# A change to a kernel

A Trainium2 kernel in raw Bass. Each change is traced through the code before it is run; then its result is given, and at the end why.

## The inputs

From the reference program:

~~~python
D_MODEL = 1024
BATCH = 1
SEQ = 256
DEPTH = 1
CONV_CH = D_MODEL
CONV_WIDTH = 31
N_HEADS = 16
HEAD_DIM = 64
ATTN_DIM = N_HEADS * HEAD_DIM
DILATION_GROUPS = ((128, 1), (512, 4), (2048, 16))
ATTN_BLOCK = 128
D_FF = 2816
FFN_CONV_WIDTH = 3
EPS = 1e-6
SPLITS = (2 * CONV_CH, 2 * CONV_CH + ATTN_DIM, 2 * CONV_CH + 2 * ATTN_DIM, 2 * CONV_CH + 3 * ATTN_DIM)
IN_COLS = 2 * CONV_CH + 3 * ATTN_DIM + 2 * D_MODEL
MLA_HEADS = 8
MLA_NOPE_DIM = 64
MLA_ROPE_DIM = 32
MLA_QK_DIM = MLA_NOPE_DIM + MLA_ROPE_DIM
MLA_V_DIM = 64
MLA_WIDTH = MLA_HEADS * MLA_V_DIM
MLA_Q_RANK = 384
MLA_KV_RANK = 256
ROPE_THETA = 10000.0
Q_BLOCK = 128
GLA_HEADS = 4
GLA_DV = D_MODEL // 2
GLA_DK = GLA_DV // 2
GLA_HEAD_K = GLA_DK // GLA_HEADS
GLA_HEAD_V = GLA_DV // GLA_HEADS
GLA_GATE_RANK = 16
GLA_GATE_TAU = 16.0
GLA_CHUNK = 64
D_FF_2 = -(-8 * D_MODEL // (3 * 256)) * 256
NORM_EPS = 1e-6
D_IN = sum(IN_SIZES)
_drawn_inputs = setup_inputs
def setup_inputs(seed=0):
    out = dict(first_inputs(seed))
    for name, value in second_inputs(seed + 1).items():
        if name != "x":
            out[name + "_2"] = value
    return out
def setup_inputs(seed=0):
    import zlib
    import numpy as np
    out = dict(_drawn_inputs(seed))
    spreads = {}
    factors = {'gate_b': 8.0,
     'conv_b': 2.963,
     'q_norm_g': 3.24,
     'k_norm_g': 2.852,
     'ffn_conv_b': 3.359,
     'ln_mix_2': 4.66,
     'mla_norm_cq_2': 8.0,
     'mla_norm_ckv_2': 8.0,
     'gla_b_gate_2': 5.179,
     'gla_norm_2': 8.0,
     'ln_ffn_2': 13.862,
     'final_norm_2': 8.072}
    for name, (base, spread) in spreads.items():
        noise = np.random.default_rng([zlib.crc32(name.encode()), seed]).standard_normal(out[name].shape)
        drawn = base * np.exp(spread * noise) if base else spread * noise
        out[name] = __import__('jax').numpy.asarray(drawn.astype(out[name].dtype))
    for name, factor in factors.items():
        out[name] = (out[name] * factor).astype(out[name].dtype)
    return out
~~~

## The kernel

This version passes the check below. Parts that the changes do not touch are left out, as marked.

~~~python
from contextlib import ExitStack
import numpy as np
import concourse.bass as bass
from concourse import mybir
F32 = mybir.dt.float32
F32R = mybir.dt.float32r
I32 = mybir.dt.int32
ALU = mybir.AluOpType
ACT = mybir.ActivationFunctionType
P = 128
S = 256
D = 1024
KD = D // P
FT = 22
# ... lines 15 to 35 left out
def stream_jobs():
# ... lines 37 to 49 left out
    for i in range(KD):
        add(("ao", i), "w_attn_out", rng(i * P), KD)
# ... lines 52 to 72 left out
        add(("qn", i), "mla_w_uq_2", rng(192 * i, 64) + rng(192 * i + 96, 64), 3)
    for i in range(2):
        add(("qr", i), "mla_w_uq_2", sum((rng(96 * (4 * i + h) + 64, 32) for h in range(4)), []), 3)
        add(("qrs", i), "mla_w_uq_2",
            sum((rng(96 * (4 * i + h) + 80, 16) + rng(96 * (4 * i + h) + 64, 16) for h in range(4)), []), 3)
    for i in range(4):
        add(("kn", i), "mla_w_ukv_2", rng(256 * i, 64) + rng(256 * i + 128, 64), 2)
    add(("mv", 0), "mla_w_ukv_2", sum((rng(128 * h + 64, 64) for h in range(MH)), []), 2)
    for i in range(4):
        add(("og", i), "w_in_2", rng(1712 + i * P), KD)
    for i in range(16):
        add(("g2", i), "w_in_2", rng(2224 + i * P), KD)
    for i in range(KD):
        add(("go", i), "gla_w_o_2", rng(i * P), 4)
    for i in range(KD):
        add(("mo", i), "mla_w_o_2", rng(i * P), 4)
    for i in range(KD):
        add(("wo2", i), "w_out_2", rng(i * P), KD)
    for i in range(FT):
        add(("fg", i), "ffn_w_gate_2", rng(i * P), KD)
        add(("fu", i), "ffn_w_up_2", rng(i * P), KD)
    for i in range(KD):
        add(("fd", i), "ffn_w_down_2", rng(i * P), FT)
    return jobs
def place_jobs():
    at, out = 0, []
    for key, name, cols, kt in stream_jobs():
        w = len(cols) // P
        at += -at % w
        out.append((key, name, cols, kt, at))
        at += kt * w
    return out, -(-at // CB)
VECS = [("norm1_g", 8), ("gate_b", 16), ("conv_b", 8), ("conv_norm_g", 8), ("qg", 1), ("kg", 1),
        ("norm2_g", 8), ("ffn_conv_b", 44), ("ln_mix_2", 8), ("mla_norm_cq_2", 3), ("mla_norm_ckv_2", 2),
        ("gla_b_gate_2", 2), ("gla_norm_2", 1), ("ln_ffn_2", 8), ("final_norm_2", 8),
        ("conv_w", 31 * 8), ("ffn_conv_w", 3 * 44), ("inv", 1), ("sgn", 1), ("eps", 1), ("one", 1), ("sel", P)]
def vec_at():
    at, out = 0, {}
    for n, w in VECS:
        out[n] = at
        at += w
    return out, at
BEHIND = (("uv", 1), ("ckv", 0), ("fu", 1))
def milestones():
    placed, _ = place_jobs()
    where, final = {}, {}
    for key, _, cols, kt, at in placed:
        w = len(cols) // P
        where[key] = (kt, at, w)
        for k in range(kt):
            final[(at + k * w) // CB] = (key, k)
    n, ends, used, blocks = 0, {}, {}, {}
    for key, (kt, at, w) in where.items():
        for k in range(kt):
            c = (at + k * w) // CB
            if final[c] == (key, k) or k == kt - 1 or key in BEHIND:
                n += 1
                blocks[key, k] = n
                if final[c] == (key, k):
                    used[c] = n
        ends[key] = n
    return where, ends, used, blocks
CONV_V = (0, 2, 3, 5, 7)
CONV_G = (1, 4, 6)
CONV_END = 56
def conv_plan():
    beside = [{}, {}]
    done = []
    chains = [[], []]
    owed = [0.0, 0.0]
    def some(n, side, count, c):
        out = beside[n].setdefault(c, [])
        was = len(out)
        while count > 0 and chains[n]:
            for ch in chains[n][:side]:
                out.append((ch[0], ch[1]))
                ch[1] += 1
                if ch[1] == 31:
                    chains[n].remove(ch)
                    done.append((ch[0], c))
# ... lines 153 to 161 stand in the diff
            chains[i in CONV_G].append([i, 0])
    for n, side in enumerate((2, 1)):
        some(n, side, 1000, CONV_END + 1)
    return beside[0], beside[1], done
NORMS = {"n1": (8, 0, 0), "cs": (8, 1, 0), "n2": (8, 0, 1), "mix": (8, 1, 0), "cq": (3, 0, 1), "ckv": (2, 1, 0),
         "ffn": (8, 0, 0), "fin": (8, 1, 1)}
SQ_AT = {"cq": 0, "ckv": 2}
NT_AT = {"cq": 3, "ckv": 0}
def norm_counts():
    steps = {"sq": lambda k, n: n, "add": lambda k, n: max(n - 2, 0), "sum": lambda k, n: 1, "rms": lambda k, n: 1,
             "nt": lambda k, n: n * (k not in ("cs", "fin")), "nhi": lambda k, n: n * (k not in ("cs", "fin")),
             "nlv": lambda k, n: (n + 1) // 2 * (k not in ("cs", "fin")),
             "nlg": lambda k, n: n // 2 * (k not in ("cs", "fin")),
             "xgh": lambda k, n: n * (k in ("n2", "mix", "ffn")), "xgl": lambda k, n: n * (k in ("n2", "mix", "ffn"))}
    out = {}
    for what, step in steps.items():
        total, out[what] = 0, {}
        for k, (n, _, _) in NORMS.items():
            out[what][k] = total
            total += step(k, n)
    return out
def sq_slot(inst, i):
    return SQ_AT.get(inst, 0) + (0 if inst == "ckv" else (i - 1) % NSQ)
def nt_slot(inst, i):
    return (NT_AT.get(inst, 0) + i) % NSQ
GLA_AFTER = {("qn", 2): 1, ("qrs", 0): 2, ("kn", 1): 3, ("mv", 0): 4, ("og", 0): 5, ("og", 1): 6, ("og", 2): 7,
             ("og", 3): 8, ("g2", 0): 9, ("g2", 1): 10, ("g2", 2): 11, ("g2", 3): 12, ("g2", 4): 13, ("g2", 5): 14,
             ("g2", 6): 15}
def attention_fills(heads, jobs):
    left, out = list(jobs), []
    for n in range(heads + 5):
        many = 1 + (len(left) > heads + 5 - n)
        out.append(left[:many])
        left = left[many:]
    return out
def two_blocks(nc, ws, x, vecs, pos, w_gate2, tabs, masks, out):
    V, NV = vec_at()
    _, n_chunks = place_jobs()
    WHERE, ENDS, USED, BLOCKS = milestones()
    TAPS_V, TAPS_G, CONV_DONE = conv_plan()
    CONV_ORDER = [i for i, _ in CONV_DONE]
    def first_chunk(key):
        return WHERE[key][1] // CB
    def last_chunk(key):
        kt, at, w = WHERE[key]
        return (at + kt * w - 1) // CB
    def ahead(c):
        return min(2 if c == 0 else c + AHEAD, n_chunks - 1)
    with ExitStack() as st:
        def sem(name):
            return st.enter_context(nc.semaphore(name))
        def sb(c, name, shape, dt=F32):
            return c.enter_context(nc.sbuf_tensor(name, shape, dt))
        px = [st.enter_context(nc.psum_tensor(f"px{i}", [P, 512], F32)) for i in range(8)]
        raw = sb(st, "raw", [P, NRAW, CW])
        whi = sb(st, "whi", [P, NSL, CW], F32R)
        wlo = sb(st, "wlo", [P, NSL, CW], F32R)
        X = sb(st, "X", [P, KD, S])
        hx = sb(st, "hx", [P, KD, 2, S], F32R)
        vc = sb(st, "vc", [P, NV])
        hb = sb(st, "hb", [P, 16])
        cw5 = sb(st, "cw5", [P, 31 * 8])
        qg8 = sb(st, "qg8", [P, 1])
        cg5 = sb(st, "cg5", [P, 8])
        ones = sb(st, "ones", [P, P])
        bd = sb(st, "bd", [P, P])
        ident = sb(st, "ident", [P, P])
        rope = sb(st, "rope", [P, 4, S])
        wg2 = sb(st, "wg2", [80, S])
        caus = sb(st, "caus", [P, S])
        rst = sb(st, "rst", [P, 2, 512])
        sq = sb(st, "sq", [P, NSQ, S])
        sqa = sb(st, "sqa", [P, 2, S])
        with ExitStack() as c:
            Q = sb(c, "Q", [P, KD, S])
            K = sb(c, "K", [P, KD, S])
            VT = sb(c, "VT", [P, 2, D])
            GA = sb(c, "GA", [P, KD, S])
            GB = sb(c, "GB", [P, KD, S])
            CI = sb(c, "CI", [P, KD, S + 30])
# ... lines 242 to 303 left out
        HX, AX, FX, AX2 = pairs(hx, KD), pairs(ax, KD), pairs(fx, FT), pairs(ax2, 4)
# ... lines 305 to 340 left out
        ACC = {i: px[3][:, S * (n % 2):S * (n % 2) + S] for n, i in enumerate(CONV_V)}
        TAP = {}
        for s_, plan in ((s_tapv, TAPS_V), (s_tapg, TAPS_G)):
            n = 0
            for c in sorted(plan):
                for i, j in plan[c]:
                    n += s_ is s_tapv or j > 0
                    TAP[i, j] = (s_, n)
# ... lines 349 to 371 left out
        def _(e):
            uses, turn, seen = [0] * 8, {}, [-1]
            JOBS, SMALL, VALUES, LINEAR = (0, 1, 2, 3), (4, 5, 6), (7,), (4, 5, 6, 7)
            FEW = (0, 1, 2)
# ... lines 376 to 384 left out
            def job(key, xs, ready=None, rings=None):
                kt, at_, w = WHERE[key]
                rings = rings or (JOBS, JOBS)
                banks = [take((key, t), rings[t]) for t in range(1 if w == 1 else 2)]
                for k in range(kt):
                    if ready:
                        ready(k)
                    c, o = (at_ + k * w) // CB, (at_ + k * w) % CB * P
                    if c != seen[0]:
                        seen[0] = c
                        e.wait_ge(*LOW[c])
                    H, L = whi[:, c % NSL, o:o + w * P], wlo[:, c % NSL, o:o + w * P]
                    xh, xl = xs[k]
                    first, end = k == 0, k == kt - 1
                    if w == 1:
                        b = banks[0]
                        e.matmul(b[:, 0:S], H, xh, start=first, stop=False)
                        e.matmul(b[:, 0:S], H, xl, start=False, stop=False)
                        m = e.matmul(b[:, 0:S], L, xh, start=False, stop=end)
                    else:
                        for t in range(2):
                            b, ts = banks[t], slice(t * P, t * P + P)
                            e.matmul(b[:, :], xh[:, ts], H, start=first, stop=False)
                            e.matmul(b[:, :], xh[:, ts], L, start=False, stop=False)
                            m = e.matmul(b[:, :], xl[:, ts], H, start=False, stop=end)
                    if (key, k) in BLOCKS:
                        m.then_inc(s_mm, 1)
            def sums(inst, ring=SMALL):
                n, half, _ = NORMS[inst]
                b = take(("sum", inst), ring)
                e.wait_ge(s_con, 1)
                if n > 2:
                    e.wait_ge(s_add, FROM["add"][inst] + n - 2)
                else:
                    e.wait_ge(s_sq, FROM["sq"][inst] + 1)
                e.matmul(b[:, 0:S], ones[:, :], sqa[:, half, :], start=True, stop=False, skip_group_check=True)
                e.wait_ge(s_sq, FROM["sq"][inst] + n)
                e.matmul(b[:, 0:S], ones[:, :], sq[:, sq_slot(inst, n - 1), :], start=False, stop=True,
                         skip_group_check=True).then_inc(s_sum, 1)
            def normed(inst):
                def ready(k):
                    if k % 2:
                        e.wait_ge(s_nlg, FROM["nlg"][inst] + k // 2 + 1)
                    else:
                        e.wait_ge(s_nlv, FROM["nlv"][inst] + k // 2 + 1)
                return ready
            def scores(a, h, parts):
                b = take(("sc", a, h), SMALL)
                n = 2 * len(parts)
                i = 0
                for q_, k_ in parts:
                    for o_, x_, y_ in ((b[:, 0:S], q_[:, P:S], k_[:, 0:S]), (b[:, S:S + P], q_[:, 0:P], k_[:, 0:P])):
                        i += 1
                        m = e.matmul(o_, x_, y_, start=(i == 1), stop=(i >= n - 1), skip_group_check=True)
                m.then_inc(s_sc[a], 1)
            def turn_probs(a, h, sP_):
                j = h % 3
                b = take(("tr", a, h), SMALL)
                e.wait_ge(s_nrm[a], h + 1)
                e.wait_ge(s_con, 6)
                e.transpose(b[:, 0:P], sP_[:, j, S:384], ident[:, :])
                e.transpose(b[:, P:S], sP_[:, j, 0:P], ident[:, :])
                e.transpose(b[:, S:384], sP_[:, j, P:S], ident[:, :]).then_inc(s_tr[a], 1)
            pair = {}
            def values(a, h, vt, sT_):
                j, o = h % 2, 64 * (h % 2)
                if h % 2 == 0:
                    pair[0] = take(("pv", a, h // 2), VALUES)
                b = pair[0]
                e.wait_ge(*BANK["tr", a, h])
                e.matmul(b[o:o + 64, 0:S], vt[:, 0, 64 * h:64 * h + 64], sT_[:, j, 0:S], start=True, stop=False,
                         skip_group_check=True)
                e.matmul(b[o:o + 64, P:S], vt[:, 1, 64 * h:64 * h + 64], sT_[:, j, S:384], start=False, stop=True,
                         skip_group_check=True).then_inc(s_pv[a], 1)
            def head_sums(m):
                b = take(("hs", m), SMALL)
                e.wait_ge(s_hsq, m + 1)
                e.wait_ge(s_con, 5)
                e.matmul(b[:, 0:S], bd[:, :], hsq[:, m % 3, :], start=True, stop=True).then_inc(s_hsum, 1)
            sums("n1")
            for i in range(KD):
                job(("ag", i), HX, normed("n1") if i == 0 else None, rings=(FEW,))
                job(("av", i), HX, rings=(FEW,))
            for n in range(2):
                job(("v", n), HX, rings=(FEW, SMALL))
            def qkg(m):
                job(QKG[m], HX, rings=(FEW,))
                if 0 <= m - 2 < 16:
                    head_sums(m - 2)
            for m in range(10):
                qkg(m)
            for n in range(NH + 5):
                if n < NH:
                    o, j = 64 * (n % 2), n // 2
                    e.wait_ge(s_hsc, 2 * j + 2)
                    if n == 0:
                        for key in (("v", 0), ("v", 1)):
                            for t in range(2):
                                e.wait_ge(*BANK[key, t])
                    scores(0, n, [(Q[o:o + 64, j, :], K[o:o + 64, j, :])])
                for m in FILL1[n]:
                    qkg(m)
                if 0 <= n - 5 < NH:
                    values(0, n - 5, VT, sT)
                if 0 <= n - 4 < NH:
# ... lines 490 to 498 stand in the diff
                e.wait_ge(s_clo, k + 1)
            for i in range(KD):
                job(("co", i), HX, conv_out if i == 0 else None)
            def mixed(k):
                e.wait_ge(s_mixh[0], k + 1)
                e.wait_ge(s_mixl[0], k + 1)
            for i in range(KD):
                job(("wo", i), AX, mixed if i == 0 else None)
            def gained(inst):
                def ready(k):
                    e.wait_ge(s_xgl, FROM["xgl"][inst] + k + 1)
                return ready
            def ffn(f):
                kg, ku, kdn, inst, _, _, after, _ = FFNS[f]
                job((kg, 0), HX, gained(inst))
                sums(inst)
                job((ku, 0), HX)
                job((kg, 1), HX)
                job((ku, 1), HX)
                for i in range(2, FT):
                    job((kg, i), HX, normed(inst) if i == 2 else None)
                    job((ku, i), HX)
                def gated(k):
                    if k < FT - 2:
                        e.wait_ge(s_flg[f], k + 1)
                    else:
                        e.wait_ge(s_flv[f], k - FT + 3)
                for i in range(KD):
                    job((kdn, i), FX, gated if i == 0 else None)
            ffn(0)
            job(("cq", 0), HX, gained("mix"))
            sums("mix")
            job(("cq", 1), HX)
            job(("cq", 2), HX)
            job(("ckv", 0), HX)
            job(("ckv", 1), HX, normed("mix"))
            sums("cq")
            job(("kr", 0), HX)
            sums("ckv")
            job(("gq", 0), HX)
            b = take("dl", SMALL)
            e.wait_ge(s_glr, 1)
            e.wait_ge(s_wg2, 16)
            e.matmul(b[:, 0:S], wg2[64:80, 0:P], glr[64:80, :], start=True, stop=True, skip_group_check=True)
            e.matmul(b[:, S:2 * S], wg2[64:80, P:2 * P], glr[64:80, :], start=False, stop=True,
                     skip_group_check=True).then_inc(s_dl, 1)
            b = take("rk", SMALL)
            e.wait_ge(*BANK[("kr", 0), 0])
            e.matmul(b[:, 0:S], vc[0:64, V["sel"]:V["sel"] + P], glr[0:64, :], start=True, stop=True).then_inc(s_rk, 1)
            for key in (("gq", 1), ("gk", 0), ("gk", 1), ("gv", 0)):
                job(key, HX)
            def products(n):
                if n == 0:
                    q_, k_ = gq, gk
                else:
                    q_, k_ = QL[n % 2], KL[n % 2]
                bs = [take(("pr", n, par), LINEAR) for par in range(2)]
                if n == 0:
                    for key in (("gq", 0), ("gq", 1), ("gk", 0), ("gk", 1)):
                        e.wait_ge(*BANK[key, 0])
                else:
                    e.wait_ge(s_ql, n)
                    e.wait_ge(s_kl, n)
                for par in range(2):
                    o = 64 * par
                    for i in range(4):
                        p_, t = i // 2, i % 2
                        m = e.matmul(bs[par][:, i * P:i * P + P], k_[o:o + 64, p_, t * P:t * P + P],
                                     q_[o:o + 64, p_, t * P:t * P + P], start=(i == 0), stop=True, skip_group_check=True)
                m.then_inc(s_pr, 1)
            def turn_keys():
                b = take("tk", LINEAR)
                e.wait_ge(s_dk, 1)
                for t in range(2):
                    for p_ in range(2):
                        m = e.transpose(b[:, t * S + p_ * P:t * S + p_ * P + P], KL[1][:, p_, t * P:t * P + P], ident[:, :])
                m.then_inc(s_tk, 1)
            def chunk_sums():
                bs = [take(("cu", ci), LINEAR) for ci in range(3)]
                e.wait_ge(*BANK["tk"])
# ... lines 579 to 627 left out
            for i in range(4):
                job(("qn", i), CX[0:3], ready if i == 0 else None)
                linear(("qn", i))
            for i in range(2):
                job(("qr", i), CX[0:3])
                job(("qrs", i), CX[0:3])
                linear(("qrs", i))
            ready = normed("ckv")
            for i in range(4):
                job(("kn", i), CX[3:5], ready if i == 0 else None)
                linear(("kn", i))
            job(("mv", 0), CX[3:5])
            linear(("mv", 0))
            for i in range(4):
                job(("og", i), HX)
                linear(("og", i))
            def late(key):
# ... lines 645 to 647 left out
                job(key, CX[0:4] if key[0] == "go" else HX)
# ... lines 649 to 672 left out
            for i in range(KD):
                job(("mo", i), AX2, heads2_out if i == 0 else None)
# ... lines 675 to 677 left out
            for i in range(KD):
                job(("wo2", i), MX, mixed2 if i == 0 else None)
# ... lines 680 to 682 left out
        def _(e):
# ... lines 684 to 734 left out
            def products(c):
                for i, j in TAPS_G.get(c, ()):
# ... lines 737 to 742 left out
                    else:
                        if j > 4:
                            e.wait_ge(*TAP[i, j - 4])
                        elif i != CONV_G[0]:
                            e.wait_ge(*TAP[CONV_G[CONV_G.index(i) - 1], 30])
# ... lines 748 to 751 left out
            def conv_square(c):
                for n, i in conv_squares.get(c, ()):
                    e.wait_ge(*TAP[i, 30])
# ... lines 755 to 837 left out
            for i in range(KD):
                beside(("ao", i))
# ... lines 840 to 845 left out
                elif i == 2:
                    conv_square(CONV_END + 2)
                    e.wait_ge(*TAP[CONV_ORDER[-1], 30])
# ... lines 849 to 862 left out
            for i in range(KD):
                beside(("co", i))
                split_high(0, i, GA, ax[:, i, 0, :], ENDS["ao", 7])
# ... lines 866 to 1090 left out
        def _(e):
# ... lines 1092 to 1139 left out
            def taps(c):
                for i, j in TAPS_V.get(c, ()):
                    a, w = CI[:, i, j:j + S], cw5[:, j * 8 + i:j * 8 + i + 1]
                    if j == 0:
# ... lines 1144 to 1146 left out
                        if i in CONV_V[2:]:
                            e.wait_ge(*TAP[CONV_V[CONV_V.index(i) - 2], 30])
                        e.tensor_scalar(ACC[i], a, w, vec("conv_b", i), ALU.mult, ALU.add).then_inc(s_tapv, 1)
                    else:
                        e.wait_ge(*TAP[i, j - 1])
# ... lines 1152 to 1218 left out
            for i in range(KD):
                beside(("ao", i))
# ... lines 1221 to 1226 left out
                e.wait_ge(s_mm, ENDS["ao", i])
                e.wait_ge(*BANK[("g", 8 + i), 0])
                e.scalar_tensor_tensor(out=GB[:, i, :], in0=GB[:, i, :], scalar=1.0, in1=px_of[("ao", i), 0][:, 0:S],
                                       op0=ALU.add, op1=ALU.mult).then_inc(BANK[("ao", i), 0][0], 1)
# ... lines 1231 to 1246 left out
            for i in range(KD):
                beside(("co", i))
                e.wait_ge(*BANK[("g", i), 0])
                mix(0, ("co", i), i, GA, GB, ("ao", i))
# ... lines 1251 to 1549 left out
        def _(e):
# ... lines 1551 to 1590 left out
            def taps(c):
                for i, j in TAPS_G.get(c, ()):
                    if j:
                        e.wait_ge(s_prod, PROD[i, j])
                        if j > 1:
                            e.wait_ge(*TAP[i, j - 1])
# ... lines 1597 to 1626 left out
            beside(("ao", 0))
# ... lines 1628 to 1632 left out
            for i in range(1, KD):
                beside(("ao", i))
# ... lines 1635 to 1640 left out
            for i in range(KD):
                split_low(0, i, GA, ax[:, i, 1, :], ax[:, i, 0, :], ENDS["ao", 7])
# ... lines 1643 to 1807 left out
~~~

## The check

Each version is built for the chip and then run in the instruction-level simulator with its race detector on. The run must end, and the outputs must be finite and agree with the reference within bounds. A version can fail by a data race, a semaphore race, a deadlock, NaN or inf, wrong values, a read of memory that it has not written, or a refusal by the build. The simulator fills memory that was never written with NaN and refuses most reads of bytes that still belong to an earlier tile.

## Change 1, to the kernel above

~~~diff
--- before.py
+++ after.py
@@ -153,9 +153,10 @@
                 count -= 1
         return len(out) - was
     for c in range(CONV_END + 1):
-        quota = (2.8, 2.0 if c < 24 else 1.7)
+        quota = (2.9, 2.0 if c < 24 else 1.7)
         for n, side in enumerate((2, 1)):
-            owed[n] += quota[n]
+            if chains[n]:
+                owed[n] += quota[n]
             owed[n] -= some(n, side, int(owed[n]), c)
         if c < 16 and c % 2:
             i = c // 2
@@ -490,9 +491,10 @@
                     turn_probs(0, n - 4, sP)
             def heads_out(k):
                 e.wait_ge(*BANK["pv", 0, k])
-            e.wait_ge(*TAP[CONV_V[-1], 30])
-            for i in range(KD):
-                job(("ao", i), AX, heads_out if i == 0 else None)
+            for i in range(KD):
+                if i == 2:
+                    e.wait_ge(*TAP[CONV_V[-1], 30])
+                job(("ao", i), AX, heads_out if i == 0 else None, rings=(FEW,) if i < 2 else None)
                 if i == 2:
                     sums("cs")
             def conv_out(k):
~~~

### Trace

1. The diff, hunk by hunk.
 - `conv_plan`: the Vector quota goes from 2.8 to 2.9. `owed[n]` grows only while `chains[n]` is non-empty. This changes `TAPS_V`, `TAPS_G`, `CONV_DONE`, `CONV_ORDER`, and so the step at which taps, products and squares stand.
 - PE stream: the wait on `TAP[CONV_V[-1], 30]` moves from before `("ao", 0)` to before `("ao", 2)`. `ao` 0 and 1 take `rings=(FEW,)`, banks px[0..2]. Later ones keep `JOBS`, px[0..3].

2. Chain arrivals. Chain i is appended at the end of c = 2i+1: V chains 0, 2, 3, 5, 7 are available from c = 2, 6, 8, 12, 16, and G chains 1, 4, 6 from c = 4, 10, 14. Could a tap now come before its input? Old V credit at c is 2.8(c+1), new is 2.9(c-1). The new one is smaller for every c up to 56. G loses 2.0 x 4 = 8 credits. Neither queue's cumulative tap count runs ahead of the old plan, and no chain gets a tap before it is appended.

3. Does V finish? There are 155 taps. Chain 0 alone gets int(11.6) = 11 by c = 5, so the list does not empty before chain 2 comes. A middle point: chain 0 ends near c = 19 at about 51 taps, with chain 2 at 20. The last chain, 7, ends when 2.9m reaches 155, m = 54, c = 55. The old plan reached 2.8 x 56 = 156.8, also at c = 55. Nothing spills to `CONV_END + 1`.

4. Does G finish? There are 93 taps. c = 4..23 gives 40. Then 1.7 x 31 = 52.7 gives 92 at c = 54, and 1.7 x 32 = 54.4 covers 93 at c = 55. The old plan had 48 by c = 23 and needed 27 more steps, ending at c = 50. G taps now stand at c = 51..55, but still within the range.

5. Completion order. At c = 55 the loop takes n = 0 first, so `done` ends with 7, then 6. `CONV_ORDER[-1]` becomes 6, on `s_tapg`. Does the Scalar wait on it miss chain 7? `conv_square` waits `TAP[i, 30]` for each i it squares, so chain 7's square has its own wait if it is in `conv_squares`. The table's construction and the final square are left out. It is evidently built from the plan, which already mixed V and G ends.

6. Product ring. At c = 4 the old plan had 10 owed G taps at once; the new one has 2. Products with j > 4 wait `TAP[i, j - 4]`, and the first ones of a chain wait the previous chain's tap 30. These follow chain order and do not depend on c. Could c = 51..55 make Scalar and GpSimd wait on each other? Scalar issues a step's products and GpSimd its taps under the same c, at most 2 a step there. The surrounding lines are left out; no printed line shows a cycle.

7. Accumulators. `ACC` alternates halves of px[3]. A chain's j = 0 waits for tap 30 of the V chain two before it. At most the two oldest chains run, and 0, 2, 3, 5, 7 end in that order, so 3 follows 0 and 5 follows 2. This closes.

8. PE against px[3]. The Trainium skill's PSUM page makes a PE write beside a Vector access in one bank and quadrant a collision, even at other columns. `ao` 0 and 1 have w = 1, so `rings[0]` is `FEW` and they touch only px[0..2]. `ao` 2 is the first job that may take px[3], and the wait precedes its `take`. Chain 5 ends near c = 48, before chain 7, on the same queue with per-tap waits. The bank is quiet.

9. Bank turnover between `FEW` and `JOBS`. If `ao` 2 lands on a bank of `ao` 0, it needs Vector's `then_inc(BANK[("ao", i), 0][0], 1)`. That instruction needs only `s_mm` and the `g` bank, both earlier in PE order. The body of `take` is left out, but px[0..2] were shared by rings already and releases count per bank.

10. Deadlock on the moved wait. Vector places tap 30 of chain 7 at c = 55, before the work whose result is `ao` 2. Moving the wait later only relaxes PE. `sums("cs")` still comes after it.

11. Data read by `ao` 0 and 1: `AX`, guarded by `heads_out` at i = 0. Vector's write of `GB` is in `ao` order and not in px[3]. `ax` is rewritten only after `ENDS["ao", 7]`.

12. Forecast. The riskiest new access is the early `ao` matmuls while `ACC` is live in px[3]; `rings=(FEW,) if i < 2` together with the wait at i == 2 closes it. What remains is the omitted handling of squares for two chains ending at c = 55. No printed line fails, so a pass is expected.

Verdict before the run: it passes the check (chance of passing: 77 in 100).

### Result

The version passed the check. It also gave the right result on a Trainium2 chip.

## Why change 1 passed

A near version deadlocked:

~~~text
DeadlockException: Deadlock detected!
simulate(): machine quiescent with 7 timeline(s) still parked — deadlock:
  Core 0: PE waits for DVE, DVE waits for PE.
  Core 0: PE is stuck at I-1701 (EventSemaphore, just before kernel.py:402): s_tapv (Sem139) is 153 and must be >= 155. DVE I-10733 (TensorScalarPtr, kernel.py:1153) would add 1, but comes 2 instructions after I-10730, where DVE is stuck; 1 more instruction would add to it.
  Core 0: DVE is stuck at I-10730 (EventSemaphore, just before kernel.py:1230): s_mm (Sem118) is 56 and must be >= 57. PE I-1733 (Matmult, kernel.py:404) would add 1, but comes 25 instructions after I-1701, where PE is stuck; 261 more instructions would add to it.
[cut]
~~~

From that version to this one:

~~~diff
--- before.py
+++ after.py
@@ -154,5 +154,5 @@
         return len(out) - was
     for c in range(CONV_END + 1):
-        quota = (2.8, 2.0 if c < 24 else 1.7)
+        quota = (2.9, 2.0 if c < 24 else 1.7)
         for n, side in enumerate((2, 1)):
             if chains[n]:
@@ -492,7 +492,8 @@
             def heads_out(k):
                 e.wait_ge(*BANK["pv", 0, k])
-            e.wait_ge(*TAP[CONV_V[-1], 30])
-            for i in range(KD):
-                job(("ao", i), AX, heads_out if i == 0 else None)
+            for i in range(KD):
+                if i == 2:
+                    e.wait_ge(*TAP[CONV_V[-1], 30])
+                job(("ao", i), AX, heads_out if i == 0 else None, rings=(FEW,) if i < 2 else None)
                 if i == 2:
                     sums("cs")
~~~

The riskiest point is the end of the Vector tap plan. With the guard `if chains[n]:`, credit starts at c = 2, when chain 0 is available. At 2.9 the cumulative credit is 153.7 at c = 54 and 156.6 at c = 55, so all 155 taps are placed by `CONV_END`. With the same guard and 2.8, the near version had 55 earning steps, c = 2 to 56: at most 154 credits, short of 155. The rest fell to `some(n, side, 1000, CONV_END + 1)`. Its message shows `s_tapv` at 153, so two taps were left; the 154th credit was likely lost to rounding under `int`.

Those taps stood on DVE behind the wait for `s_mm` 57, the `("ao", 0)` job. PE stood at `e.wait_ge(*TAP[CONV_V[-1], 30])`, before that job. That is the cycle.

The new version breaks it twice: the plan ends in time, and PE issues `ao` 0 and 1 before the wait. `rings=(FEW,)` keeps those two jobs in px[0..2], away from `ACC` in px[3]. The Trainium skill's PSUM page makes a PE write beside a Vector access in one bank and quadrant a collision, whatever the columns. The rule against the cycle comes from the code and the message. Each of the two edits alone: not run.

The trace in hindsight. Steps 3, 8 and 10 decided it: 2.9 × 54 = 156.6 covers 155 taps at c = 55, and the wait still precedes the first job that may use px[3]. The recounts hold: G has 40 taps by c = 23 and all 93 at c = 55; chain 6 closes `done` after chain 7. The trace did not name the spill behind `ao` 0, the hazard which the guard creates at 2.8, though step 3 checked its absence. Steps 5, 6, 9 and 10 leaned on left-out lines: the squares table, the products, the body of `take` and the placing of the steps. The pass settles the doubts of steps 5 and 6 for this version.

To carry over. When a change alters the credit or start of a planned interleaving, sum the credit to the last step against the item count, and see whether spilled items land behind a wait whose producer waits for them. If a wait that guards a PSUM bank moves later, check that the jobs now ahead of it cannot take that bank.
